# A change to a kernel

A Trainium2 kernel in raw Bass. Each change is traced through the code before it is run; then its result is given, and at the end why.

## The inputs

From the reference program:

~~~python
D_MODEL = 1024
BATCH = 1
SEQ = 1024
DEPTH = 1
HEAD_DIM = 64
ATTN_HEADS = 8
ATTN_KV_HEADS = 2
ATTN_GROUP = ATTN_HEADS // ATTN_KV_HEADS
WINDOW = 128
ATTN_WIDTH = ATTN_HEADS * HEAD_DIM
ATTN_KV_WIDTH = ATTN_KV_HEADS * HEAD_DIM
RET_HEADS = 4
RET_HEAD_DIM = 128
RET_WIDTH = RET_HEADS * RET_HEAD_DIM
RET_CHUNK = 128
PEER_HEADS = 8
PEER_N_KEYS = 128
PEER_N_EXPERTS = PEER_N_KEYS * PEER_N_KEYS
PEER_QUERY_DIM = 256
PEER_HALF_DIM = PEER_QUERY_DIM // 2
PEER_TOPK = 16
PEER_BLOCK = 128
DEEPNORM_ALPHA = (2 * DEPTH) ** 0.25
DEEPNORM_BETA = (8 * DEPTH) ** -0.25
LN_EPS = 1e-5
GN_EPS = 1e-5
IN_SPLITS = (ATTN_WIDTH, ATTN_KV_WIDTH, ATTN_KV_WIDTH, RET_WIDTH, RET_WIDTH, RET_WIDTH, RET_WIDTH, D_MODEL, D_MODEL)
IN_WIDTH = sum(IN_SPLITS)
V_COLUMN_GROUPS = (2, 5)
kernel_name = "hybrid_swa_retention_peer_deepnorm"
_drawn_inputs = setup_inputs
def setup_inputs(seed: int = 0) -> dict:
    key = jax.random.key(seed)
    ks = jax.random.split(key, 16)
    f32 = jnp.float32
    def normal(k, shape, scale):
        return jax.random.normal(k, shape, f32) * scale
    col_scale = np.concatenate([np.full((w,), DEEPNORM_BETA if i in V_COLUMN_GROUPS else 1.0, np.float32)
                                for i, w in enumerate(IN_SPLITS)])
    return {
        "x": normal(ks[0], (BATCH, SEQ, D_MODEL), 1.0),
        "w_in": normal(ks[1], (DEPTH, D_MODEL, IN_WIDTH), D_MODEL ** -0.5) * jnp.asarray(col_scale),
        "attn_sinks": normal(ks[2], (DEPTH, ATTN_HEADS), 0.5),
        "ret_gn_gain": 1.0 + normal(ks[3], (DEPTH, RET_WIDTH), 0.02),
        "w_attn_branch": normal(ks[4], (DEPTH, ATTN_WIDTH, D_MODEL), DEEPNORM_BETA * ATTN_WIDTH ** -0.5),
        "w_ret_branch": normal(ks[5], (DEPTH, RET_WIDTH, D_MODEL), DEEPNORM_BETA * RET_WIDTH ** -0.5),
        "w_out": normal(ks[6], (DEPTH, D_MODEL, D_MODEL), DEEPNORM_BETA * D_MODEL ** -0.5),
        "ln_mix_gain": 1.0 + normal(ks[7], (DEPTH, D_MODEL), 0.02),
        "ln_mix_bias": normal(ks[8], (DEPTH, D_MODEL), 0.02),
        "w_peer_query": normal(ks[9], (DEPTH, D_MODEL, PEER_HEADS * PEER_QUERY_DIM), D_MODEL ** -0.5),
        "peer_sub_keys": normal(ks[10], (DEPTH, 2, PEER_N_KEYS, PEER_HALF_DIM), PEER_HALF_DIM ** -0.5),
        "peer_down": normal(ks[11], (DEPTH, PEER_N_EXPERTS, D_MODEL), D_MODEL ** -0.5),
        "peer_up": normal(ks[12], (DEPTH, PEER_N_EXPERTS, D_MODEL), DEEPNORM_BETA),
        "ln_ffn_gain": 1.0 + normal(ks[13], (DEPTH, D_MODEL), 0.02),
        "ln_ffn_bias": normal(ks[14], (DEPTH, D_MODEL), 0.02),
    }
def setup_inputs(seed=0):
    import zlib
    import numpy as np
    out = dict(_drawn_inputs(seed))
    spreads = {}
    factors = {'attn_sinks': 4.683, 'ret_gn_gain': 5.16, 'ln_ffn_gain': 2.741, 'ln_ffn_bias': 2.873}
    for name, (base, spread) in spreads.items():
        noise = np.random.default_rng([zlib.crc32(name.encode()), seed]).standard_normal(out[name].shape)
        drawn = base * np.exp(spread * noise) if base else spread * noise
        out[name] = __import__('jax').numpy.asarray(drawn.astype(out[name].dtype))
    for name, factor in factors.items():
        out[name] = (out[name] * factor).astype(out[name].dtype)
    return out
~~~

## The kernel

This version passes the check below. Parts that the changes do not touch are left out, as marked.

~~~python
from contextlib import ExitStack
import concourse.bass as bass
import numpy as np
from concourse import mybir
F32 = mybir.dt.float32
U32 = mybir.dt.uint32
ALU = mybir.AluOpType
ACT = mybir.ActivationFunctionType
AX = mybir.AxisListType.X
P = 128
D = 1024
KD = D // P
S = 1024
TILES = 2
NT = TILES * P
BLOCKS = S // NT
HD, KVH, GROUP = 64, 2, 4
AH = KVH * GROUP
RH = 4
PH, TOPK, NK = 8, 16, 128
SLOTS = PH * TOPK
ALPHA = float(2.0 ** 0.25)
EPS = 1e-5
FAR = 1.0e30
LOWEST = -3.0e38
RING = 10
PAIR = 2
GROUPS = TILES * SLOTS // PAIR
TGROUPS = SLOTS // PAIR
_ROUNDS = -(-GROUPS // (RING // PAIR))
_SHORT = _ROUNDS * (RING // PAIR) - GROUPS
PLACE = [j for r in range(_ROUNDS) for j in range(RING // PAIR - ((r + 1) * _SHORT // _ROUNDS > r * _SHORT // _ROUNDS))]
WRING = 3
BANKS = 6
PARTS = (
    [("kv",), ("qa", 0), ("qa", 1), ("scores", 0, 0), ("qr", 0), ("turn", 0, 0), ("scores", 0, 1),
     ("qr", 1), ("pv", 0, 0), ("turn", 0, 1), ("scores", 1, 0), ("kr", 0), ("pv", 0, 1), ("turn", 1, 0),
     ("scores", 1, 1), ("kr", 1), ("pv", 1, 0), ("turn", 1, 1), ("vr", 0), ("pv", 1, 1), ("vr", 1),
# ... lines 39 to 41 left out
       for p in ([("gate", m), ("gate", m + 1)] if m else []) + [("branch", m), ("branch", m + 1)]]
    + [("out", n) for n in range(4)] + [("norm", 0), ("x1turn", 0), ("norm", 1), ("x1turn", 1)]
    + [p for h in range(PH) for p in (("query", h), ("halves", h))]
    + [("pick", 0, s) for s in range(6)] + [("publish",)]
)
TAIL = tuple(("pick", 1, s) for s in range(6))
PAIRS = [p for p in PARTS if p[0] in ("kv", "qa", "qr", "kr", "vr", "gr", "gate", "out", "query")
         or (p[0] == "branch" and p[1] % 2 == 0)]
PAIR_AT = {p: n for n, p in enumerate(PAIRS)}
for _m in range(1, KD, 2):
    PAIR_AT[("branch", _m)] = PAIR_AT[("branch", _m - 1)]
USES = []
for _p in PARTS:
    _n = {"scores": 2, "turn": 2, "ret_scores": 2, "ret_out": 2, "x1turn": 2, "norm": 0, "pick": 0, "publish": 0}
    USES += [(*_p, i) for i in range(_n.get(_p[0], 1))]
USE_AT = {u: n for n, u in enumerate(USES)}
LAST_USE = [USE_AT[(p[0], p[1] + 1, 0) if p[0] == "branch" else (*p, 0)] for p in PAIRS]
BANK_USES = [len(range(b, len(USES), BANKS)) for b in range(BANKS)]
BUF_PAIRS = [len(range(b, len(PAIRS), WRING)) for b in range(WRING)]
C_IDENT, C_DIST, C_RMASK, C_QDEC, C_KDEC, C_IOTA, C_END = np.cumsum([0, P, 2 * P, RH * P, RH * P, RH, TOPK]).tolist()
R_MG, R_MB, R_FG, R_FB, R_GN, R_SINK, R_END = np.cumsum([0, D, D, D, D, RH * P, AH]).tolist()
def log_gammas():
    return np.log1p(-(2.0 ** (-5.0 - np.arange(RH, dtype=np.float32)))).astype(np.float32)
# ... lines 65 to 70 left out
    pos = np.arange(P, dtype=np.float32)
# ... lines 72 to 78 left out
def build(nc, xT_d, xn_d, w_d, keys_d, const_d, par_d, rows_d, out_d):
    slopes = [float(2.0 ** (-8.0 * (h + 1) / AH)) for h in range(AH)]
    chunk_decay = [float(np.exp(np.float32(P) * g)) for g in log_gammas()]
    with ExitStack() as ctx:
        def sb(name, shape, dt=F32):
            return ctx.enter_context(nc.sbuf_tensor(name, shape, dt))
        def sem(name):
            return ctx.enter_context(nc.semaphore(name))
        ps = ctx.enter_context(nc.psum_tensor("ps", [P, 8, 512], F32))
        acc = ps[:, BANKS:8, :].rearrange("p a b -> p (a b)")
        const = sb("const", [P, C_END])
# ... lines 90 to 94 left out
        iota = const[:, C_IOTA:C_END]
        par = sb("par", [P, R_END])
        keys = sb("keys", [P, 2, NK])
        weights = sb("weights", [P, WRING, 2, KD, P])
        rows = sb("rows", [P, RING, 2, D])
# ... lines 100 to 105 left out
        vr = sb("vr", [P, TILES, RH * P])
        gates = sb("gates", [P, 2, 2, NT])
        pick8k = sb("pick8k", [P, 2, D])
        probs = pick8k[:, 0, :].rearrange("p (j s) -> p j s", j=GROUP)
        probsT = pick8k[:, 1, :].rearrange("p (k n) -> p k n", k=2)
        cand = pick8k[:, :, :].rearrange("p a b -> p (a b)").rearrange("p (h c) -> p h c", h=PH)
        attnT = sb("attnT", [P, GROUP, NT])
        retT = pick8k[:, 1, :].rearrange("p (h n) -> p h n", h=RH)
        maskedT = sb("maskedT", [P, RH * P])
# ... lines 115 to 118 left out
        merged = sb("merged", [P, KD, NT])
        qT = merged[:, 0:GROUP, :]
        swish = merged[:, GROUP:, :].rearrange("p a b -> p (a b)").rearrange("p (t n) -> p t n", t=TILES)
        onehot = merged[:, :, :].rearrange("p a b -> p (a b)").rearrange("p (s a) -> p s a", a=TOPK)
        queryT = attnT[:, 0:2, :]
        small = sb("small", [P, 32])
        stats = sb("stats", [P, RH, 6])
# ... lines 126 to 129 left out
        rest = vr[:, 0, :].rearrange("p (a c) -> p a c", a=2)
        val = maskedT[:, :].rearrange("p (t a h k) -> p t a h k", t=TILES, a=2, h=PH)
        idx = kd[:, :].bitcast(U32).rearrange("p (t a h k) -> p t a h k", t=TILES, a=2, h=PH)
        idxf, posf = (qd[:, 2 * i:2 * i + 2, :] for i in range(2))
        part_e = ret[:, 0:2 * SLOTS].rearrange("p (a s) -> p a s", a=2)
        posu = ret[:, 2 * SLOTS:].bitcast(U32).rearrange("p (a s) -> p a s", a=2)
        topv = sb("topv", [P, PH, TOPK])
        topp = sb("topp", [P, SLOTS], U32)
# ... lines 138 to 141 left out
        gate = sb("gate", [P, TILES, SLOTS])
# ... lines 143 to 147 left out
        fstats = sb("fstats", [P, 2, 6])
        fmv = sb("fmv", [P, 2])
        frstd = sb("frstd", [P, 1])
        const_landed = sem("const_landed")
        landed = [sem(f"weights_landed{b}") for b in range(WRING)]
        xT_landed, xn_landed = sem("xT_landed"), sem("xn_landed")
        bank_full = sem("bank_full")
        emptied = [sem(f"bank_emptied{b}") for b in range(BANKS)]
        state_zeroed = sem("state_zeroed")
        max_ready, exp_done, probs_ready = sem("max_ready"), sem("exp_done"), sem("probs_ready")
        qd_ready, ret_ready, x1_ready = sem("qd_ready"), sem("ret_ready"), sem("x1_ready")
        gdiff_ready, gexp_done = sem("gdiff_ready"), sem("gate_exp_done")
        swish_exp = sem("swish_exp")
        mix_step, fin_step = sem("mix_step"), sem("fin_step")
# ... lines 162 to 168 left out
        def at(b, per, n):
            return b * per + n
        def started(b):
            return not isinstance(b, int) or b > 0
        def filled(b, *use):
            return at(b, len(USES), USE_AT[use] + 1)
        def bank_no(*use):
            return USE_AT[use] % BANKS
        def bank_of(*use):
            return ps[:, bank_no(*use), :]
        def free(b, *use):
            return at(b, BANK_USES[bank_no(*use)], USE_AT[use] // BANKS + 1)
        def stands(b, *uses):
            last = {bank_no(*u): u for u in sorted(uses, key=USE_AT.get)}
            return [(emptied[n], free(b, *u) + 1) for n, u in last.items()]
        def buffer(g, i):
            return PLACE[g] * PAIR + i
        def arrived(b, g):
            return at(b, 16 * PLACE.count(PLACE[g]), 16 * PLACE[:g + 1].count(PLACE[g]))
        def used_before(b, g):
            n = max([m for m in range(g) if PLACE[m] == PLACE[g]], default=None)
            if n is None:
                return at(b, GROUPS, max(m for m in range(GROUPS) if PLACE[m] == PLACE[g]) + 1 - GROUPS) if started(b) else None
            return at(b, GROUPS, n + 1)
        def settle(eng):
            eng.sem_inc(passed[eng is pool_engine], 1)
        def spread(g, mix, done):
            goal = min(len(PARTS), max(0, g - len(TAIL) + 1) * len(PARTS) // (GROUPS - len(TAIL) - 4))
            while done[0] < goal:
                next(mix)
                done[0] += 1
        block = ctx.enter_context(nc.Block())
        @block.sync
        def _(sp):
            sp.dma_start(const[:, :], const_d).then_inc(const_landed, 16)
            def loads(b):
                if started(b):
                    sp.wait_ge(bank_full, at(b, len(USES), 0))
                sp.dma_start(xT[:, :, :], xT_d[bass.ds(b, 1)].rearrange("b p k n -> (b p) k n")).then_inc(xT_landed, 16)
                for n, pair in enumerate(PAIRS):
                    if n >= WRING:
                        sp.wait_ge(bank_full, at(b, len(USES), LAST_USE[n - WRING] + 1))
                    elif started(b):
                        last = max(m for m in range(len(PAIRS)) if m % WRING == n)
                        sp.wait_ge(bank_full, at(b - 1, len(USES), LAST_USE[last] + 1))
                    sp.dma_start(weights[:, n % WRING].rearrange("p u k c -> p (u k c)"),
                                 w_d[n]).then_inc(landed[n % WRING], 16)
                    if isinstance(b, int) and n == 0:
                        sp.dma_start(par[:, :], par_d).then_inc(const_landed, 16)
                        sp.dma_start(keys[:, :, :], keys_d).then_inc(const_landed, 16)
                    if pair == ("gate", 5):
                        sp.wait_ge(bank_full, filled(b, "ret_turn", 1, 0))
                        sp.dma_start(x1n[:, :, :],
                                     xn_d[bass.ds(b, 1)].rearrange("b p t d -> (b p) t d")).then_inc(xn_landed, 16)
            loads(0)
            with sp.Fori(1, BLOCKS) as b:
                loads(b)
        @block.gpsimd
        def _(pool):
            def gathers(b):
                for g in range(GROUPS):
                    t, s0 = g // TGROUPS, (g % TGROUPS) * PAIR
                    if g % TGROUPS == 0:
                        pool.wait_ge(published, at(b, TILES, t + 1))
                    if used_before(b, g) is not None:
                        pool.wait_ge(up_done, used_before(b, g))
                        settle(pool)
                    for i in range(PAIR):
                        buf = buffer(g, i)
                        pool.indirect_dma_start(
                            out=rows[:, buf].rearrange("p a d -> p (a d)"), out_offset=None, in_=rows_d,
                            in_offset=bass.IndirectOffsetOnAxis(ap=expert[:, t, s0 + i:s0 + i + 1], axis=0),
                        ).then_inc(gathered[buf], 16)
            gathers(0)
            with pool.Fori(1, BLOCKS) as b:
                gathers(b)
        @block.scalar
        def _(act):
            def copy(out, use, b, scale=1.0, part=None):
                act.wait_ge(bank_full, filled(b, *use))
                bank = bank_of(*use)
                act.activation(out, bank if part is None else bank[part], ACT.Copy, scale=scale).then_inc(emptied[bank_no(*use)], 1)
            def mixer(b, parts=PARTS):
                for part in parts:
# ... lines 253 to 283 left out
                    elif kind in ("gr", "gate"):
# ... lines 285 to 290 left out
                        elif started(b):
                            for bank_emptied, turn in stands(b - 1, ("branch", KD - 2 + n, 0)):
                                act.wait_ge(bank_emptied, turn)
                        ins = act.activation(gates[:, n % 2].rearrange("p a n -> p (a n)"), bank, ACT.Exp, scale=-1.0)
                        if kind == "gate":
                            ins.then_inc(emptied[bank_no(*part, 0)], 1)
                        else:
                            ins.then_inc(swish_exp, 1)
                    elif kind == "ret_turn":
                        c = pos[0]
                        act.wait_ge(bank_full, filled(b, *part, 0))
                        bank = bank_of(*part, 0)
                        act.activation(retT[:, :, c * P:c * P + P],
                                             bank.rearrange("p (h n) -> p h n", h=RH), ACT.Copy).then_inc(emptied[bank_no(*part, 0)], 1)
                    elif kind == "x1turn":
                        t = pos[0]
                        for i in range(2):
                            act.wait_ge(bank_full, filled(b, *part, i))
                            bank = bank_of(*part, i)
                            act.activation(xT[:, 4 * i:4 * i + 4, t * P:t * P + P],
                                                 bank.rearrange("p (k n) -> p k n", k=4), ACT.Copy).then_inc(emptied[bank_no(*part, i)], 1)
                    elif kind == "query":
                        copy(queryT[:, :, :].rearrange("p a n -> p (a n)"), (*part, 0), b)
                    elif kind == "pick" and pos[1] == 5:
                        t = pos[0]
                        act.wait_ge(gdiff_ready, at(b, TILES, t + 1))
                        act.activation(topv[:, :, :], topv[:, :, :], ACT.Exp).then_inc(gexp_done, 1)
                    yield
            def peer(b, mix):
                done = [0]
                tail = mixer(b, TAIL)
                for g in range(GROUPS):
                    act.wait_ge(dots_done, at(b, GROUPS, g + 1))
                    if g > 1:
                        act.wait_ge(diag_ready, at(b, GROUPS, g - 1))
                    act.activation(hact[:, g % 2, :], hdot[:, g % 2, :], ACT.Gelu).then_inc(gelu_done, 1)
                    if g < len(TAIL):
                        next(tail)
                    if mix:
                        spread(g, mix, done)
# ... lines 331 to 333 left out
            def store(b, t):
                act.wait_ge(out_ready, at(b, TILES, t + 1))
                act.dma_start(out_d[bass.ds(b, 1), t].rearrange("b p d -> (b p) d"), y[:, :]).then_inc(stored, 16)
            act.sem_inc(stored, 16)
            act.wait_ge(const_landed, 48)
            for _ in mixer(0):
                pass
            with act.Fori(0, BLOCKS - 1) as b:
                peer(b, mixer(b + 1))
            peer(BLOCKS - 1, None)
            act.wait_ge(stored, 16 * (TILES * BLOCKS + 1))
        @block.tensor
        def _(pe):
            def mixer(b, parts=PARTS):
                for part in parts:
                    kind, *pos = part
                    if part in PAIR_AT:
                        n = PAIR_AT[part]
                        if kind != "branch" or pos[0] % 2 == 0:
                            pe.wait_ge(landed[n % WRING], at(b, 16 * BUF_PAIRS[n % WRING], 16 * (n // WRING + 1)))
                        w = weights[:, n % WRING]
                    if part == ("kv",):
                        pe.wait_ge(xT_landed, at(b, 16, 16))
                    last = None
                    if kind in ("qa", "qr", "kr", "gate", "query", "kv", "vr", "gr"):
                        if part == ("query", 0):
                            for bank_emptied, turn in stands(b, *(("x1turn", t, i) for t in range(TILES) for i in range(2))):
# ... lines 361 to 503 left out
            def up(b, g):
                t, s0 = g // TGROUPS, (g % TGROUPS) * PAIR
                if g == TGROUPS:
                    pe.wait_ge(acc_read, at(b, TILES, 1))
                pe.wait_ge(diag_ready, at(b, GROUPS, g + 1))
                for i in range(PAIR):
                    buf = buffer(g, i)
                    for n in range(2):
                        last = pe.matmul(acc[:, n * 512:n * 512 + 512], diag[:, g % 2, i, :],
                                         rows[:, buf, 1, n * 512:n * 512 + 512],
                                         start=s0 + i == 0, stop=s0 + i == SLOTS - 1, skip_group_check=True)
                last.then_inc(up_done, 1)
            def peer(b, mix):
                done = [0]
                for g in range(GROUPS):
                    if mix:
                        spread(g, mix, done)
                    if g:
                        up(b, g - 1)
                up(b, GROUPS - 1)
            pe.wait_ge(const_landed, 48)
            for _ in mixer(0):
                pass
            with pe.Fori(0, BLOCKS - 1) as b:
# ... lines 528 to 530 left out
        def _(dve):
            def mixer(b, parts=PARTS):
                chain = 0 if parts is PARTS else MIX_STEPS
                def count():
                    nonlocal chain
                    chain += 1
                    return at(b, MIX_STEPS + TAIL_STEPS, chain)
                def top16(vals, ids, src, scratch):
                    dve.max(vals[:, 0:8], src).then_inc(mix_step, 1)
                    dve.wait_ge(mix_step, count())
                    settle(dve)
                    dve.max_index(ids[:, 0:8], vals[:, 0:8], src)
                    dve.match_replace(scratch, vals[:, 0:8], src, LOWEST).then_inc(mix_step, 1)
                    dve.wait_ge(mix_step, count())
                    settle(dve)
                    dve.max(vals[:, 8:16], scratch).then_inc(mix_step, 1)
                    dve.wait_ge(mix_step, count())
                    settle(dve)
                    return dve.max_index(ids[:, 8:16], vals[:, 8:16], scratch)
                for part in parts:
                    kind, *pos = part
                    first = isinstance(b, int) and b == 0
                    if kind == "kv":
                        dve.wait_ge(bank_full, filled(b, *part, 0))
                        bank = bank_of(*part, 0)
                        dve.tensor_copy(kT[:, 0, :], kT[:, 2, :])
# ... lines 557 to 560 left out
                    elif kind == "scores":
                        c, h = pos
                        lo = P if first and c == 0 else 0
                        for i in range(2):
                            dve.wait_ge(bank_full, filled(b, *part, i))
                            bank = bank_of(*part, i)
                            for j in range(2):
                                ins = dve.scalar_tensor_tensor(
                                    out=probs[:, 2 * i + j, lo:], in0=dist[:, lo:], scalar=-slopes[h * GROUP + 2 * i + j],
                                    in1=bank[:, j * NT + lo:(j + 1) * NT], op0=ALU.mult, op1=ALU.add)
                            ins.then_inc(emptied[bank_no(*part, i)], 1)
                        for bank_emptied, turn in stands(b, (*part, 0), (*part, 1)):
                            dve.wait_ge(bank_emptied, turn)
                        dve.tensor_reduce(small[:, 0:4], probs[:, :, lo:], AX, ALU.max).then_inc(mix_step, 1)
                        dve.wait_ge(mix_step, count())
                        sinks = par[:, R_SINK + h * GROUP:R_SINK + (h + 1) * GROUP]
                        dve.tensor_tensor(small[:, 0:4], small[:, 0:4], sinks, ALU.max).then_inc(mix_step, 1)
                        dve.wait_ge(mix_step, count())
                        dve.tensor_scalar(small[:, 4:8], small[:, 0:4], -1.0, None, ALU.mult)
                        dve.tensor_tensor(small[:, 8:12], sinks, small[:, 0:4], ALU.subtract).then_inc(max_ready, 1)
                        dve.wait_ge(exp_done, at(b, 2 * KVH, c * KVH + h + 1))
                        dve.tensor_tensor(small[:, 20:24], small[:, 12:16], small[:, 16:20], ALU.add).then_inc(mix_step, 1)
                        dve.wait_ge(mix_step, count())
                        dve.reciprocal(small[:, 24:28], small[:, 20:24]).then_inc(mix_step, 1)
# ... lines 585 to 673 left out
                    elif kind == "out":
# ... lines 675 to 680 left out
                        dve.scalar_tensor_tensor(out=to, in0=to, scalar=ALPHA,
                                                       in1=bank.rearrange("p (t n) -> p t n", t=TILES),
                                                       op0=ALU.mult, op1=ALU.add).then_inc(emptied[bank_no(*part, 0)], 1)
                    elif kind == "norm":
                        t = pos[0]
                        for bank_emptied, turn in stands(b, *(("out", n, 0) for n in range(4))):
                            dve.wait_ge(bank_emptied, turn)
                        for i in range(2):
                            ins = dve.bn_stats(stats[:, i, :], x1n[:, t, i * 512:i * 512 + 512])
                        ins.then_inc(mix_step, 1)
                        dve.wait_ge(mix_step, count())
                        settle(dve)
# ... lines 693 to 695 left out
                        dve.tensor_scalar(x1n[:, t, :], x1n[:, t, :], mv[:, 0, 0:1], rstd[:, 0:1],
                                               ALU.subtract, ALU.mult).then_inc(mix_step, 1)
                        dve.wait_ge(mix_step, count())
                        dve.tensor_tensor(x1n[:, t, :], x1n[:, t, :], par[:, R_MG:R_MB], ALU.mult).then_inc(mix_step, 1)
                        dve.wait_ge(mix_step, count())
                        dve.tensor_tensor(x1n[:, t, :], x1n[:, t, :], par[:, R_MB:R_FG], ALU.add).then_inc(x1_ready, 1)
                    elif kind == "halves":
                        h = pos[0]
                        dve.wait_ge(bank_full, filled(b, *part, 0))
                        bank = bank_of(*part, 0)
                        settle(dve)
                        for t in range(TILES):
                            for half in range(2):
                                ins = top16(val[:, t, half, h, :], idx[:, t, half, h, :],
                                            bank[:, (t * 2 + half) * P:(t * 2 + half + 1) * P],
                                            rest[:, half, 0:P])
                        ins.then_inc(emptied[bank_no(*part, 0)], 1)
                    elif kind == "pick":
                        t, s = pos
                        if s == 0:
                            if t == 0:
                                for bank_emptied, turn in stands(b, ("halves", PH - 1, 0)):
                                    dve.wait_ge(bank_emptied, turn)
                            dve.tensor_tensor(
                                cand.rearrange("p h (i j) -> p h i j", i=TOPK),
                                val[:, t, 0].unsqueeze(3).to_broadcast([P, PH, TOPK, TOPK]),
                                val[:, t, 1].unsqueeze(2).to_broadcast([P, PH, TOPK, TOPK]), ALU.add).then_inc(mix_step, 1)
                            dve.wait_ge(mix_step, count())
                            dve.tensor_copy(idxf[:, :, :], idx[:, t].rearrange("p a h k -> p a (h k)")).then_inc(mix_step, 1)
                            dve.wait_ge(mix_step, count())
                            settle(dve)
                        elif s in (1, 2):
                            for h in range(PH // 2 * (s - 1), PH // 2 * s):
                                ins = top16(topv[:, h, :], topp[:, h * TOPK:(h + 1) * TOPK], cand[:, h, :],
                                            rest[:, h % 2, :])
                            ins.then_inc(mix_step, 1)
                            dve.wait_ge(mix_step, count())
                            if s == 1:
                                settle(dve)
                        elif s in (3, 4):
                            a = s - 3
                            dve.tensor_scalar(posu[:, a, :], topp[:, :], *((4, None, ALU.logical_shift_right)
                                                   if a == 0 else (TOPK - 1, None, ALU.bitwise_and))).then_inc(mix_step, 1)
                            dve.wait_ge(mix_step, count())
                            dve.tensor_copy(posf[:, a, :], posu[:, a, :]).then_inc(mix_step, 1)
                            dve.wait_ge(mix_step, count())
                            dve.tensor_tensor(onehot, posf[:, a, :].unsqueeze(2).to_broadcast([P, SLOTS, TOPK]),
                                                   iota.unsqueeze(1).to_broadcast([P, SLOTS, TOPK]), ALU.is_equal).then_inc(mix_step, 1)
                            dve.wait_ge(mix_step, count())
                            hot = onehot.rearrange("p (h s) a -> p h s a", h=PH)
                            ids = idxf[:, a, :].rearrange("p (h a) -> p h a", h=PH)
                            dve.tensor_tensor(hot, hot, ids.unsqueeze(2).to_broadcast([P, PH, TOPK, TOPK]), ALU.mult).then_inc(mix_step, 1)
                            dve.wait_ge(mix_step, count())
                            dve.tensor_reduce(part_e[:, a, :], onehot, AX, ALU.add).then_inc(mix_step, 1)
                            dve.wait_ge(mix_step, count())
                        else:
                            dve.scalar_tensor_tensor(out=expert_next[:, t, :], in0=part_e[:, 0, :], scalar=float(NK),
                                                     in1=part_e[:, 1, :], op0=ALU.mult, op1=ALU.add)
                            dve.tensor_copy(gsum[:, 0, :], topv[:, :, 0]).then_inc(mix_step, 1)
                            dve.wait_ge(mix_step, count())
                            dve.tensor_tensor(topv[:, :, :], topv[:, :, :],
                                              gsum[:, 0, :].unsqueeze(2).to_broadcast([P, PH, TOPK]),
                                              ALU.subtract).then_inc(gdiff_ready, 1)
                            dve.wait_ge(gexp_done, at(b, TILES, t + 1))
                            dve.tensor_reduce(gsum[:, 0, :], topv[:, :, :], AX, ALU.add).then_inc(mix_step, 1)
                            dve.wait_ge(mix_step, count())
                            dve.reciprocal(gsum[:, 1, :], gsum[:, 0, :]).then_inc(mix_step, 1)
                            dve.wait_ge(mix_step, count())
                            dve.tensor_tensor(gate_next[:, t, :].rearrange("p (h k) -> p h k", h=PH), topv[:, :, :],
                                                   gsum[:, 1, :].unsqueeze(2).to_broadcast([P, PH, TOPK]), ALU.mult).then_inc(mix_step, 1)
                            dve.wait_ge(mix_step, count())
                    elif kind == "publish":
# ... lines 768 to 785 left out
            def publish(t):
                dve.tensor_copy(gate[:, t, :], gate_next[:, t, :])
                dve.tensor_copy(x1[:, t, :], x1n[:, t, :])
                dve.tensor_copy(expert[:, t, :], expert_next[:, t, :]).then_inc(published, 1)
            def finish(b, t):
                n = 0
                def count():
                    nonlocal n
                    n += 1
                    return at(b, FIN_STEPS * TILES, FIN_STEPS * t + n)
                dve.wait_ge(up_done, at(b, GROUPS, TGROUPS * (t + 1)))
                dve.wait_ge(stored, at(b, 16 * TILES, 16 * (t + 1)))
                dve.scalar_tensor_tensor(out=y[:, :], in0=x1[:, t, :], scalar=ALPHA, in1=acc,
                                         op0=ALU.mult, op1=ALU.add).then_inc(acc_read, 1)
                dve.wait_ge(acc_read, at(b, TILES, t + 1))
                for i in range(2):
                    ins = dve.bn_stats(fstats[:, i, :], y[:, i * 512:i * 512 + 512])
                ins.then_inc(fin_step, 1)
                dve.wait_ge(fin_step, count())
                settle(dve)
                dve.bn_aggr(fmv[:, :], fstats[:, :, :].rearrange("p a s -> p (a s)")).then_inc(fin_step, 1)
                dve.wait_ge(fin_step, count())
                inverse_root(fin_step, count, frstd[:, :], fmv[:, 1:2], roottmp[:, 0:1])
                dve.tensor_scalar(y[:, :], y[:, :], fmv[:, 0:1], frstd[:, 0:1], ALU.subtract, ALU.mult).then_inc(fin_step, 1)
                dve.wait_ge(fin_step, count())
                dve.tensor_tensor(y[:, :], y[:, :], par[:, R_FG:R_FB], ALU.mult).then_inc(fin_step, 1)
                dve.wait_ge(fin_step, count())
                dve.tensor_tensor(y[:, :], y[:, :], par[:, R_FB:R_GN], ALU.add).then_inc(out_ready, 1)
                assert n == FIN_STEPS
            MIX_STEPS, TAIL_STEPS, FIN_STEPS = 247, 42, 16
            def dots(b, g):
                t = g // TGROUPS
                for i in range(PAIR):
                    buf = buffer(g, i)
                    dve.wait_ge(gathered[buf], arrived(b, g))
                    ins = dve.tensor_tensor_reduce(rows[:, buf, 0, :], rows[:, buf, 0, :], x1[:, t, :], 1.0, 0.0,
                                                   ALU.mult, ALU.add, hdot[:, g % 2, i:i + 1])
                ins.then_inc(dots_done, 1)
            def diagonals(b, g):
                t, s0 = g // TGROUPS, (g % TGROUPS) * PAIR
                dve.wait_ge(gelu_done, at(b, GROUPS, g + 1))
                if g > 1:
                    dve.wait_ge(up_done, at(b, GROUPS, g - 1))
                for i in range(PAIR):
                    ins = dve.tensor_scalar(diag[:, g % 2, i, :], ident, hact[:, g % 2, i:i + 1],
                                            gate[:, t, s0 + i:s0 + i + 1], ALU.mult, ALU.mult)
                ins.then_inc(diag_ready, 1)
            def peer(b, mix):
                done = [0]
                tail = mixer(b, TAIL)
                for g in range(GROUPS):
                    dots(b, g)
                    if g:
                        diagonals(b, g - 1)
                    if g < len(TAIL):
                        next(tail)
                    elif g == len(TAIL):
                        publish(1)
                    if mix:
                        spread(g - 1, mix, done)
                    if g == TGROUPS + 1:
                        finish(b, 0)
                diagonals(b, GROUPS - 1)
                finish(b, 1)
            dve.wait_ge(const_landed, 48)
            for bank in range(BANKS):
                dve.sem_inc(emptied[bank], 1)
            dve.memset(small[:, :], 0.0)
# ... lines 854 to 863 left out
def kernel(**inputs):
# ... lines 865 to 871 left out
    qa, ka, va, qr, kr, vr, gr, ga, gb = (a["w_in"][0][:, splits[i]:splits[i + 1]] for i in range(9))
    def unit(w):
        return w.reshape(-1, P, P).transpose(1, 0, 2)
    heads = _np.concatenate([_np.r_[j * HD:(j + 1) * HD, (j + GROUP) * HD:(j + GROUP + 1) * HD] for j in range(GROUP)])
    qa = qa[:, heads]
    wa, wr = a["w_attn_branch"][0][heads], a["w_ret_branch"][0]
    wo, wq = a["w_out"][0], a["w_peer_query"][0]
    def col(w, n):
        return unit(w[:, n * P:(n + 1) * P])
    def pair(p):
        kind, i = p[0], p[1] if len(p) > 1 else 0
        if kind == "kv":
            return col(ka, 0), col(va, 0)
        if kind == "gate":
            return col(ga, i), col(gb, i)
        if kind == "branch":
            return tuple(_np.concatenate([col(wa, m), col(wr, m)], axis=1) for m in (i, i + 1))
        w = {"qa": qa, "qr": qr, "kr": kr, "vr": vr, "gr": gr, "out": wo, "query": wq}[kind]
        return col(w, 2 * i), col(w, 2 * i + 1)
    weights = _np.stack([_np.stack(pair(p), axis=1).reshape(P, 2 * D) for p in PAIRS])
    par = _np.concatenate([a[n][0] for n in ("ln_mix_gain", "ln_mix_bias", "ln_ffn_gain", "ln_ffn_bias",
                                             "ret_gn_gain", "attn_sinks")])
# ... lines 894 to 904 left out
    args = [nc.dram_tensor(k, v.shape, _mybir.dt.from_np(v.dtype), kind="ExternalInput").ap()
            for k, v in arrays.items()]
    out = nc.dram_tensor("out_dram", (BLOCKS, TILES, P, D), F32, kind="ExternalOutput").ap()
# ... lines 908 to 911 left out
~~~

## The check

Each version is built for the chip and then run in the instruction-level simulator with its race detector on. The run must end, and the outputs must be finite and agree with the reference within bounds. A version can fail by a data race, a semaphore race, a deadlock, NaN or inf, wrong values, a read of memory that it has not written, or a refusal by the build. The simulator fills memory that was never written with NaN and refuses most reads of bytes that still belong to an earlier tile. The race detector takes semaphore waits and drains, with what follows from them, as order. Queue order serves between TensorE's matmuls and transposes, except in the row-tile case below; on another engine it does not order a compute instruction's write after an earlier compute instruction's read, whatever the distance. It also counts as data races, when nothing orders them, two engines on one PSUM bank and 32-partition quadrant, reads included; two matmuls from different row tiles of one tiling mode into one bank and quadrant; and two Pool instructions in which different Q7 cores both read or both write the same 16 partitions, the cores being counted from each operand's start partition. A wait on an engine's compute instruction covers its earlier compute instructions. Most reads of SBUF or PSUM bytes last written under another tensor's name are refused, padding included.

## Change 1, to the kernel above

~~~diff
--- before.py
+++ after.py
@@ -32,6 +32,7 @@
 PLACE = [j for r in range(_ROUNDS) for j in range(RING // PAIR - ((r + 1) * _SHORT // _ROUNDS > r * _SHORT // _ROUNDS))]
 WRING = 3
 BANKS = 6
+PICKS = ["rows", "columns", "softmax"]
 PARTS = (
     [("kv",), ("qa", 0), ("qa", 1), ("scores", 0, 0), ("qr", 0), ("turn", 0, 0), ("scores", 0, 1),
      ("qr", 1), ("pv", 0, 0), ("turn", 0, 1), ("scores", 1, 0), ("kr", 0), ("pv", 0, 1), ("turn", 1, 0),
@@ -42,9 +43,13 @@
        for p in ([("gate", m), ("gate", m + 1)] if m else []) + [("branch", m), ("branch", m + 1)]]
     + [("out", n) for n in range(4)] + [("norm", 0), ("x1turn", 0), ("norm", 1), ("x1turn", 1)]
     + [p for h in range(PH) for p in (("query", h), ("halves", h))]
-    + [("pick", 0, s) for s in range(6)] + [("publish",)]
+    + [("pick", 0, s) for s in PICKS] + [("publish",)]
 )
-TAIL = tuple(("pick", 1, s) for s in range(6))
+TAIL = tuple([("rank", h) for h in range(PH)] + [("pick", 1, s) for s in PICKS])
+TAIL_EVERY = 2
+TAIL_GROUPS = TAIL_EVERY * len(TAIL)
+_LONG = ("halves", "kv", "qa", "qr", "kr", "vr", "gr", "gate", "out", "query", "scores", "ret_out", "norm")
+EFFORT = np.cumsum([4 if p[0] in _LONG or p[0] == "pick" else 2 for p in PARTS]).tolist()
 PAIRS = [p for p in PARTS if p[0] in ("kv", "qa", "qr", "kr", "vr", "gr", "gate", "out", "query")
          or (p[0] == "branch" and p[1] % 2 == 0)]
 PAIR_AT = {p: n for n, p in enumerate(PAIRS)}
@@ -52,7 +57,7 @@
     PAIR_AT[("branch", _m)] = PAIR_AT[("branch", _m - 1)]
 USES = []
 for _p in PARTS:
-    _n = {"scores": 2, "turn": 2, "ret_scores": 2, "ret_out": 2, "x1turn": 2, "norm": 0, "pick": 0, "publish": 0}
+    _n = {"scores": 2, "turn": 2, "ret_scores": 2, "ret_out": 2, "x1turn": 2, "norm": 0, "rank": 0, "pick": 0, "publish": 0}
     USES += [(*_p, i) for i in range(_n.get(_p[0], 1))]
 USE_AT = {u: n for n, u in enumerate(USES)}
 LAST_USE = [USE_AT[(p[0], p[1] + 1, 0) if p[0] == "branch" else (*p, 0)] for p in PAIRS]
@@ -108,7 +113,7 @@
         pick8k = sb("pick8k", [P, 2, D])
         probs = pick8k[:, 0, :].rearrange("p (j s) -> p j s", j=GROUP)
         probsT = pick8k[:, 1, :].rearrange("p (k n) -> p k n", k=2)
-        cand = pick8k[:, :, :].rearrange("p a b -> p (a b)").rearrange("p (h c) -> p h c", h=PH)
+        cand = pick8k[:, 0, 0:2 * TOPK * TOPK].rearrange("p (h c) -> p h c", h=2)
         attnT = sb("attnT", [P, GROUP, NT])
         retT = pick8k[:, 1, :].rearrange("p (h n) -> p h n", h=RH)
         maskedT = sb("maskedT", [P, RH * P])
@@ -119,7 +124,8 @@
         merged = sb("merged", [P, KD, NT])
         qT = merged[:, 0:GROUP, :]
         swish = merged[:, GROUP:, :].rearrange("p a b -> p (a b)").rearrange("p (t n) -> p t n", t=TILES)
-        onehot = merged[:, :, :].rearrange("p a b -> p (a b)").rearrange("p (s a) -> p s a", a=TOPK)
+        kept = merged[:, :, :].rearrange("p a b -> p (a b)").rearrange("p (h a n) -> p h a n", h=PH, a=2)
+        onehot = gates[:, :, :, :].rearrange("p a b n -> p (a b n)").rearrange("p (s a) -> p s a", a=TOPK)
         queryT = attnT[:, 0:2, :]
         small = sb("small", [P, 32])
         stats = sb("stats", [P, RH, 6])
@@ -148,13 +154,14 @@
         fstats = sb("fstats", [P, 2, 6])
         fmv = sb("fmv", [P, 2])
         frstd = sb("frstd", [P, 1])
-        const_landed = sem("const_landed")
+        const_landed, par_landed, keys_landed = sem("const_landed"), sem("par_landed"), sem("keys_landed")
         landed = [sem(f"weights_landed{b}") for b in range(WRING)]
         xT_landed, xn_landed = sem("xT_landed"), sem("xn_landed")
         bank_full = sem("bank_full")
         emptied = [sem(f"bank_emptied{b}") for b in range(BANKS)]
         state_zeroed = sem("state_zeroed")
         max_ready, exp_done, probs_ready = sem("max_ready"), sem("exp_done"), sem("probs_ready")
+        scores_kept = sem("scores_kept")
         qd_ready, ret_ready, x1_ready = sem("qd_ready"), sem("ret_ready"), sem("x1_ready")
         gdiff_ready, gexp_done = sem("gdiff_ready"), sem("gate_exp_done")
         swish_exp = sem("swish_exp")
@@ -193,14 +200,16 @@
         def settle(eng):
             eng.sem_inc(passed[eng is pool_engine], 1)
         def spread(g, mix, done):
-            goal = min(len(PARTS), max(0, g - len(TAIL) + 1) * len(PARTS) // (GROUPS - len(TAIL) - 4))
+            if g < TAIL_GROUPS:
+                return
+            share = EFFORT[-1] * (g - TAIL_GROUPS + 1) / (GROUPS - TAIL_GROUPS - 4)
+            goal = sum(effort <= share for effort in EFFORT)
             while done[0] < goal:
                 next(mix)
                 done[0] += 1
         block = ctx.enter_context(nc.Block())
         @block.sync
         def _(sp):
-            sp.dma_start(const[:, :], const_d).then_inc(const_landed, 16)
             def loads(b):
                 if started(b):
                     sp.wait_ge(bank_full, at(b, len(USES), 0))
@@ -214,8 +223,10 @@
                     sp.dma_start(weights[:, n % WRING].rearrange("p u k c -> p (u k c)"),
                                  w_d[n]).then_inc(landed[n % WRING], 16)
                     if isinstance(b, int) and n == 0:
-                        sp.dma_start(par[:, :], par_d).then_inc(const_landed, 16)
-                        sp.dma_start(keys[:, :, :], keys_d).then_inc(const_landed, 16)
+                        sp.dma_start(const[:, :], const_d).then_inc(const_landed, 16)
+                    if isinstance(b, int) and n == WRING - 1:
+                        sp.dma_start(par[:, :], par_d).then_inc(par_landed, 16)
+                        sp.dma_start(keys[:, :, :], keys_d).then_inc(keys_landed, 16)
                     if pair == ("gate", 5):
                         sp.wait_ge(bank_full, filled(b, "ret_turn", 1, 0))
                         sp.dma_start(x1n[:, :, :],
@@ -309,9 +320,14 @@
                             bank = bank_of(*part, i)
                             act.activation(xT[:, 4 * i:4 * i + 4, t * P:t * P + P],
                                                  bank.rearrange("p (k n) -> p k n", k=4), ACT.Copy).then_inc(emptied[bank_no(*part, i)], 1)
+                    elif kind == "halves":
+                        h = pos[0]
+                        act.wait_ge(bank_full, filled(b, *part, 0))
+                        bank = bank_of(*part, 0)
+                        act.activation(kept[:, h].rearrange("p a n -> p (a n)"), bank[:, 2 * NK:], ACT.Copy).then_inc(scores_kept, 1)
                     elif kind == "query":
                         copy(queryT[:, :, :].rearrange("p a n -> p (a n)"), (*part, 0), b)
-                    elif kind == "pick" and pos[1] == 5:
+                    elif kind == "pick" and pos[1] == "softmax":
                         t = pos[0]
                         act.wait_ge(gdiff_ready, at(b, TILES, t + 1))
                         act.activation(topv[:, :, :], topv[:, :, :], ACT.Exp).then_inc(gexp_done, 1)
@@ -324,7 +340,7 @@
                     if g > 1:
                         act.wait_ge(diag_ready, at(b, GROUPS, g - 1))
                     act.activation(hact[:, g % 2, :], hdot[:, g % 2, :], ACT.Gelu).then_inc(gelu_done, 1)
-                    if g < len(TAIL):
+                    if g < TAIL_GROUPS and g % TAIL_EVERY == 0:
                         next(tail)
                     if mix:
                         spread(g, mix, done)
@@ -335,7 +351,6 @@
                 act.wait_ge(out_ready, at(b, TILES, t + 1))
                 act.dma_start(out_d[bass.ds(b, 1), t].rearrange("b p d -> (b p) d"), y[:, :]).then_inc(stored, 16)
             act.sem_inc(stored, 16)
-            act.wait_ge(const_landed, 48)
             for _ in mixer(0):
                 pass
             with act.Fori(0, BLOCKS - 1) as b:
@@ -354,6 +369,10 @@
                         w = weights[:, n % WRING]
                     if part == ("kv",):
                         pe.wait_ge(xT_landed, at(b, 16, 16))
+                    if isinstance(b, int) and part == ("turn", 0, 0):
+                        pe.wait_ge(const_landed, 16)
+                    if isinstance(b, int) and part == ("halves", 0):
+                        pe.wait_ge(keys_landed, 16)
                     last = None
                     if kind in ("qa", "qr", "kr", "gate", "query", "kv", "vr", "gr"):
                         if part == ("query", 0):
@@ -521,7 +540,6 @@
                     if g:
                         up(b, g - 1)
                 up(b, GROUPS - 1)
-            pe.wait_ge(const_landed, 48)
             for _ in mixer(0):
                 pass
             with pe.Fori(0, BLOCKS - 1) as b:
@@ -547,6 +565,16 @@
                     dve.wait_ge(mix_step, count())
                     settle(dve)
                     return dve.max_index(ids[:, 8:16], vals[:, 8:16], scratch)
+                def combine(t, h):
+                    sums = cand[:, h % 2, :]
+                    dve.tensor_tensor(sums.rearrange("p (i j) -> p i j", i=TOPK),
+                                      val[:, t, 0, h].unsqueeze(2).to_broadcast([P, TOPK, TOPK]),
+                                      val[:, t, 1, h].unsqueeze(1).to_broadcast([P, TOPK, TOPK]), ALU.add).then_inc(mix_step, 1)
+                    dve.wait_ge(mix_step, count())
+                    settle(dve)
+                    top16(topv[:, h, :], topp[:, h * TOPK:(h + 1) * TOPK], sums, rest[:, 0, :]).then_inc(mix_step, 1)
+                    dve.wait_ge(mix_step, count())
+                    settle(dve)
                 for part in parts:
                     kind, *pos = part
                     first = isinstance(b, int) and b == 0
@@ -561,6 +589,9 @@
                     elif kind == "scores":
                         c, h = pos
                         lo = P if first and c == 0 else 0
+                        if first and (c, h) == (0, 0):
+                            dve.wait_ge(const_landed, 16)
+                            dve.wait_ge(par_landed, 16)
                         for i in range(2):
                             dve.wait_ge(bank_full, filled(b, *part, i))
                             bank = bank_of(*part, i)
@@ -701,53 +732,43 @@
                         dve.tensor_tensor(x1n[:, t, :], x1n[:, t, :], par[:, R_MB:R_FG], ALU.add).then_inc(x1_ready, 1)
                     elif kind == "halves":
                         h = pos[0]
-                        dve.wait_ge(bank_full, filled(b, *part, 0))
+                        dve.wait_ge(scores_kept, at(b, PH, h + 1))
                         bank = bank_of(*part, 0)
                         settle(dve)
-                        for t in range(TILES):
-                            for half in range(2):
-                                ins = top16(val[:, t, half, h, :], idx[:, t, half, h, :],
-                                            bank[:, (t * 2 + half) * P:(t * 2 + half + 1) * P],
-                                            rest[:, half, 0:P])
+                        for half in range(2):
+                            ins = top16(val[:, 0, half, h, :], idx[:, 0, half, h, :],
+                                        bank[:, half * NK:(half + 1) * NK], rest[:, half, 0:NK])
                         ins.then_inc(emptied[bank_no(*part, 0)], 1)
+                        combine(0, h)
+                    elif kind == "rank":
+                        h = pos[0]
+                        for half in range(2):
+                            top16(val[:, 1, half, h, :], idx[:, 1, half, h, :], kept[:, h, half, :],
+                                  rest[:, half, 0:NK])
+                        combine(1, h)
                     elif kind == "pick":
                         t, s = pos
-                        if s == 0:
-                            if t == 0:
-                                for bank_emptied, turn in stands(b, ("halves", PH - 1, 0)):
-                                    dve.wait_ge(bank_emptied, turn)
-                            dve.tensor_tensor(
-                                cand.rearrange("p h (i j) -> p h i j", i=TOPK),
-                                val[:, t, 0].unsqueeze(3).to_broadcast([P, PH, TOPK, TOPK]),
-                                val[:, t, 1].unsqueeze(2).to_broadcast([P, PH, TOPK, TOPK]), ALU.add).then_inc(mix_step, 1)
-                            dve.wait_ge(mix_step, count())
+                        if s == "rows":
                             dve.tensor_copy(idxf[:, :, :], idx[:, t].rearrange("p a h k -> p a (h k)")).then_inc(mix_step, 1)
                             dve.wait_ge(mix_step, count())
-                            settle(dve)
-                        elif s in (1, 2):
-                            for h in range(PH // 2 * (s - 1), PH // 2 * s):
-                                ins = top16(topv[:, h, :], topp[:, h * TOPK:(h + 1) * TOPK], cand[:, h, :],
-                                            rest[:, h % 2, :])
-                            ins.then_inc(mix_step, 1)
-                            dve.wait_ge(mix_step, count())
-                            if s == 1:
-                                settle(dve)
-                        elif s in (3, 4):
-                            a = s - 3
+                        if s in ("rows", "columns"):
+                            a = int(s == "columns")
                             dve.tensor_scalar(posu[:, a, :], topp[:, :], *((4, None, ALU.logical_shift_right)
                                                    if a == 0 else (TOPK - 1, None, ALU.bitwise_and))).then_inc(mix_step, 1)
                             dve.wait_ge(mix_step, count())
                             dve.tensor_copy(posf[:, a, :], posu[:, a, :]).then_inc(mix_step, 1)
                             dve.wait_ge(mix_step, count())
-                            dve.tensor_tensor(onehot, posf[:, a, :].unsqueeze(2).to_broadcast([P, SLOTS, TOPK]),
-                                                   iota.unsqueeze(1).to_broadcast([P, SLOTS, TOPK]), ALU.is_equal).then_inc(mix_step, 1)
-                            dve.wait_ge(mix_step, count())
-                            hot = onehot.rearrange("p (h s) a -> p h s a", h=PH)
-                            ids = idxf[:, a, :].rearrange("p (h a) -> p h a", h=PH)
-                            dve.tensor_tensor(hot, hot, ids.unsqueeze(2).to_broadcast([P, PH, TOPK, TOPK]), ALU.mult).then_inc(mix_step, 1)
-                            dve.wait_ge(mix_step, count())
-                            dve.tensor_reduce(part_e[:, a, :], onehot, AX, ALU.add).then_inc(mix_step, 1)
-                            dve.wait_ge(mix_step, count())
+                            for part_no in range(2):
+                                slots = slice(part_no * SLOTS // 2, (part_no + 1) * SLOTS // 2)
+                                dve.tensor_tensor(onehot, posf[:, a, slots].unsqueeze(2).to_broadcast([P, SLOTS // 2, TOPK]),
+                                                  iota.unsqueeze(1).to_broadcast([P, SLOTS // 2, TOPK]), ALU.is_equal).then_inc(mix_step, 1)
+                                dve.wait_ge(mix_step, count())
+                                hot = onehot.rearrange("p (h s) a -> p h s a", h=PH // 2)
+                                ids = idxf[:, a, slots].rearrange("p (h a) -> p h a", h=PH // 2)
+                                dve.tensor_tensor(hot, hot, ids.unsqueeze(2).to_broadcast([P, PH // 2, TOPK, TOPK]), ALU.mult).then_inc(mix_step, 1)
+                                dve.wait_ge(mix_step, count())
+                                dve.tensor_reduce(part_e[:, a, slots], onehot, AX, ALU.add).then_inc(mix_step, 1)
+                                dve.wait_ge(mix_step, count())
                         else:
                             dve.scalar_tensor_tensor(out=expert_next[:, t, :], in0=part_e[:, 0, :], scalar=float(NK),
                                                      in1=part_e[:, 1, :], op0=ALU.mult, op1=ALU.add)
@@ -812,7 +833,7 @@
                 dve.wait_ge(fin_step, count())
                 dve.tensor_tensor(y[:, :], y[:, :], par[:, R_FB:R_GN], ALU.add).then_inc(out_ready, 1)
                 assert n == FIN_STEPS
-            MIX_STEPS, TAIL_STEPS, FIN_STEPS = 247, 42, 16
+            MIX_STEPS, TAIL_STEPS, FIN_STEPS = 218, 109, 16
             def dots(b, g):
                 t = g // TGROUPS
                 for i in range(PAIR):
@@ -837,9 +858,10 @@
                     dots(b, g)
                     if g:
                         diagonals(b, g - 1)
-                    if g < len(TAIL):
-                        next(tail)
-                    elif g == len(TAIL):
+                    if g < TAIL_GROUPS:
+                        if g % TAIL_EVERY == 0:
+                            next(tail)
+                    elif g == TAIL_GROUPS:
                         publish(1)
                     if mix:
                         spread(g - 1, mix, done)
@@ -847,7 +869,6 @@
                         finish(b, 0)
                 diagonals(b, GROUPS - 1)
                 finish(b, 1)
-            dve.wait_ge(const_landed, 48)
             for bank in range(BANKS):
                 dve.sem_inc(emptied[bank], 1)
             dve.memset(small[:, :], 0.0)
~~~

### Trace

1. The diff in order:
- `PICKS`, `TAIL` (8 `rank` parts plus 3 picks), `TAIL_EVERY = 2`, `TAIL_GROUPS = 22`, `EFFORT`; `USES` gets `"rank": 0`.
- `cand` shrinks to `pick8k[:, 0, 0:512]`; `kept` is a new view of `merged`; `onehot` moves from `merged` to `gates`.
- `par_landed`, `keys_landed` and `scores_kept` are new; `spread` has a new goal.
- sp: `const`, `par` and `keys` load later, each on its own semaphore.
- act: `halves` copies tile 1's scores into `kept`; the tail runs every second group; the `const_landed` wait goes.
- pe: waits at `("turn", 0, 0)` and `("halves", 0)` replace the initial one.
- dve: `combine`, waits at the first `scores`, new `halves` and `rank`, picks in half-slots, constants 218 and 109, `publish(1)` at g = 22.

2. Shapes. `kept` needs 8*2*128 = 2048 elements, and `merged` has KD*NT = 2048. `onehot` needs 64*16 = 1024, and `gates` has 2*2*256 = 1024. `cand` is [P,2,256], and `rest` is [P,2,256], so `rest[:, 0, :]` matches `sums`. The act source `bank[:, 2 * NK:]` is 256 wide, like `kept[:, h]`. In a half-slot, `ids` is 64 = 4*16 and `hot` is [P,4,16,16]. All shapes agree, no buffer grows, and every input of a Vector op starts at partition 0.

3. Step counts. Old pick: 2+13+13+5+5+4 = 42, matching the old constant. The old mixer total is 247 = 96 (halves) + 42 + 109 elsewhere. New pick: rows 1+2+6 = 9, columns 8, softmax 4, so 21. `combine` has one sum, three in `top16` and one final: 5. `halves` is 6+5 = 11 per head, 88 in all, so the mixer has 109+88+21 = 218. `rank` is also 11, and the tail has 88+21 = 109. Both constants fit, so each `mix_step` wait names its own increment.

4. Do the constants arrive before use? sp issues xT, weights 0, `const`, weights 1, weights 2, `par`, `keys`; none waits in the first block. DVE's `first and (c, h) == (0, 0)` waits for `const` and `par` before `dist` or the sinks are read. Before it in `PARTS` stand only `kv` and two `qa`. PE needs `ident` first at `turn 0,0` and waits there; keys are awaited at `halves 0`. act's exponent of scores comes after DVE's `max_ready`, so later act uses follow the loads. Whether DVE's setup or `kv`, or the early act and PE parts, touch `const` lies partly in left-out lines; nothing printed shows that.

5. Bank access in `halves`. act waits `bank_full`, reads columns 256 to 511 and increments `scores_kept`. DVE waits `at(b, PH, h + 1)`: 1 for the first head of block 0, 8 for the last, 9 for the first of block 1. So PE's write, act's read and DVE's reads form a chain, and the two readers never overlap in the bank, which the Trainium skill's PSUM page requires even for reads. The single `emptied` increment per use follows both readers. PE cannot refill the bank before act has finished.

6. Is `merged` free when act writes `kept`? Its last readers are PE's `out` matmuls, earlier in PE's order than `halves`, and act waits for `halves` in `bank_full`. The values must last to the ranks in the tail. The next block's `qa` copies write `qT`, in the same bytes. act starts the mix no earlier than g = 22, after `dots_done` reaches 23. DVE issues `dots(22)` after tail step g = 20, whose steps ended in `mix_step` waits, so every rank read is complete by then. This closes on `act.wait_ge(dots_done, at(b, GROUPS, g + 1))`.

7. `gates` as `onehot`. In pick 0, DVE writes over bytes it read in `branch`; queue order alone does not cover a write after a read on Vector, but the norm and halves waits intervene. In the next block act writes `gates` in `gr` and `gate`. Its printed wait names only branch emptying, which is older than the one-hot writes. Does that leave a race with pick 1? act's wait from step 6 stands in front as well: pick softmax ran at g = 20, before `dots(22)`. Pick 0 of that block is older still. Ordered.

8. `top16` and `combine` on one engine. The Trainium skill's Vector page says the DRAIN does not make a same-engine read after write safe, so waits are needed. `val` gets its second eight from `dve.max`, followed by a wait before the last `max_index`; `combine` then reads it. `rest[:, 0]` was read by half 0's final `max_index`; the sum's `mix_step` wait covers that before `match_replace` writes 256 columns. Head h+1 reuses `rest[:, 0]` after `combine`'s final wait. `cand[:, h % 2]` is rewritten two heads later. `topp` and `idx` tails are covered by the same waits. `rank` has the same sequence; its `kept` read is covered by the earlier `scores_kept` wait. The removed `stands` wait at pick 0 is replaced by `combine`'s final one.

9. Could rank overwrite tile 0's picks? Pick 0's softmax ends in a wait, after act's exponent, and `publish` follows; ranks write `topv` and `topp` later. `idx` and `val` of tile 1 lie beside tile 0's slices. Next-block `halves` start after the tail. `pick8k`'s score readers on PE precede `halves` on PE.

10. Tail and mix schedule. DVE and act both call `next(tail)` at g = 0, 2, ..., 20, eleven parts. Rows fall at 16, columns at 18, softmax at 20, on both engines; for `rank` the printed act branches do nothing and yield. `publish(1)` at 22 precedes DVE's first mix, `spread(23)` at g = 24, and tile 1's gathers begin at group 64. At g = 123, share = EFFORT[-1]*102/102, so every part is due; DVE reaches it at iteration 124, before 127.

11. Deadlock? PE before `up(g-1)` runs parts up to goal(g); DVE runs goal(g) in iteration g+1. There DVE's `diagonals(g)` needs `up(g-2)`, which PE finished in iteration g-1, and gelu g, which act does before its own spread. Gathers trail by five groups of buffers. Goals are the same function on all engines, so a larger jump brings no cycle. Softmax at g = 20 exchanges `gdiff_ready` and `gexp_done` at the same tail index.

12. No fault is found. The riskiest access is the reuse of `merged` and `gates` across the tail and next block; act's `dots_done` wait at g = 22 closes it. The remaining risk is early constant use in unprinted lines. The forecast is a pass.

Verdict before the run: it passes the check (chance of passing: 86 in 100).

### Result

The version passed the check.

## Why change 1 passed

A near version failed with a data race:

~~~text
PsumBankConflict: PSUM bank conflict (core 0): DVE READ(ps) and the earlier Activation READ(ps) both use PSUM bank 0, partitions 0-31, and nothing orders them: the earlier instruction is Activation instruction #56 and engine DVE is only synchronized with Activation instructions through #55.
Prior Instruction I-2707 : ACT Activation wait:S[bank_full]>=67 out=[dt.float32@merged_set:[[2048, 128], [1, 256]]] in=[dt.float32@ps_set+256:[[4096, 128], [1, 256]], 0, 1, 0] func=ActivationFunctionType.Copy  update:S[scores_kept]++1
Current Instruction I-8204 : DVE Max out=[dt.float32@maskedT_set:[[512, 128], [1, 8]]] in=[dt.float32@ps_set:[[4096, 128], [1, 128]]]  update:S[mix_step]++1
~~~

From that version to this one:

~~~diff
--- before.py
+++ after.py
@@ -733,5 +733,5 @@
                     elif kind == "halves":
                         h = pos[0]
-                        dve.wait_ge(bank_full, filled(b, *part, 0))
+                        dve.wait_ge(scores_kept, at(b, PH, h + 1))
                         bank = bank_of(*part, 0)
                         settle(dve)
@@ -739,7 +739,4 @@
                             ins = top16(val[:, 0, half, h, :], idx[:, 0, half, h, :],
                                         bank[:, half * NK:(half + 1) * NK], rest[:, half, 0:NK])
-                            if half == 0:
-                                dve.wait_ge(scores_kept, at(b, PH, h + 1))
-                                settle(dve)
                         ins.then_inc(emptied[bank_no(*part, 0)], 1)
                         combine(0, h)
~~~

The easiest place to break is the bank of `halves`, which two engines now read. In `halves`, act copies `bank[:, 2 * NK:]` into `kept` while DVE ranks `bank[:, half * NK:(half + 1) * NK]`. The columns are disjoint, but the bank and the partitions are the same.

The line that keeps them apart is `dve.wait_ge(scores_kept, at(b, PH, h + 1))`, which stands before DVE's first read. Act increments `scores_kept` with its copy, and that copy waited for `bank_full`, so PE's write, act's read and DVE's reads form one chain.

The near version waited there for `bank_full` only, the same event that releases act, and waited for `scores_kept` after `half == 0`. Its message names the result: the DVE Max on `ps` and the Activation read at `ps_set+256`, both in bank 0, with DVE synchronized "only" through #55 while the copy is #56.

The rule is in the check's text (two engines on one bank and quadrant, reads included). The Trainium skill's PSUM page agrees for the chip: ScalarE and VectorE reading one bank and quadrant together raised the collision, at disjoint columns too. The near version on a chip: not run.

The single `emptied` increment comes after DVE's reads, which follow act's, so PE refills the bank only after both.

The trace in hindsight. The forecast was right. Step 5 decided it: it found the two readers of one bank and the wait that puts DVE after act, the very order the near version lacked for its first half.

The recounts agree: 218 as 109 + 88 + 21, the tail's 109 as 88 + 21, and `scores_kept` values 1, 8 and 9.

Step 4 rested partly on left-out lines for early uses of the constants; the pass settles that doubt for the simulator. Step 7 also leaned on unprinted reads of `gates` in `branch`, and the pass reports no race there.

To carry over. When a change gives a PSUM bank a second reader on another engine, check that a semaphore from the first reader is awaited before the second engine's first access to that bank; disjoint columns and a shared wait on the producer do not order the two.
